# A change to a kernel

A Trainium2 kernel in raw Bass. Each change is traced through the code before it is run; then its result is given, and at the end why.

## The inputs

From the reference program:

~~~python
D_MODEL = 2048
BATCH = 1
SEQ = 256
DEPTH = 1
CHUNK = 64
HEAD_DIM = 64
N_HEADS_SWA = 16
N_KV_SWA = 4
N_HEADS_FOX = 16
WINDOW = 128
WINDOW_CHUNKS = WINDOW // CHUNK
Q_BLOCK = 128
ROPE_THETA = 10000.0
D_FF = 5632
CONV_W = 3
EPS = 1e-5
NEG_INF = -1e30
MIX_WIDTH = (N_HEADS_SWA + N_HEADS_FOX) * HEAD_DIM
SWA_Q = N_HEADS_SWA * HEAD_DIM
SWA_KV = N_KV_SWA * HEAD_DIM
FOX_W = N_HEADS_FOX * HEAD_DIM
IN_SPLITS = (SWA_Q, SWA_KV, SWA_KV, FOX_W, FOX_W, FOX_W, N_HEADS_FOX)
IN_WIDTH = SWA_Q + 2 * SWA_KV + 3 * FOX_W + N_HEADS_FOX
kernel_name = "hymba_swa_sink_fox_convffn"
_drawn_inputs = setup_inputs
def setup_inputs(seed: int = 0) -> dict:
    key = jax.random.key(seed)
    ks = jax.random.split(key, 14)
    f32 = jnp.float32
    x = jax.random.normal(ks[0], (BATCH, SEQ, D_MODEL), f32)
    norm_mix = 1.0 + 0.02 * jax.random.normal(ks[1], (DEPTH, D_MODEL), f32)
    w_in = jax.random.normal(ks[2], (DEPTH, D_MODEL, IN_WIDTH), f32) * D_MODEL ** -0.5
    sinks = 0.5 * jax.random.normal(ks[3], (DEPTH, N_HEADS_SWA), f32)
    b_f = jax.random.uniform(ks[4], (DEPTH, N_HEADS_FOX), f32, 1.0, 5.0)
    w_o = jax.random.normal(ks[5], (DEPTH, MIX_WIDTH, D_MODEL), f32) * MIX_WIDTH ** -0.5
    norm_ffn = 1.0 + 0.02 * jax.random.normal(ks[6], (DEPTH, D_MODEL), f32)
    w_up = jax.random.normal(ks[7], (DEPTH, D_MODEL, 2 * D_FF), f32) * D_MODEL ** -0.5
    conv_w = jax.random.normal(ks[8], (DEPTH, CONV_W, 2 * D_FF), f32) * CONV_W ** -0.5
    conv_b = 0.01 * jax.random.normal(ks[9], (DEPTH, 2 * D_FF), f32)
    w_down = jax.random.normal(ks[10], (DEPTH, D_FF, D_MODEL), f32) * D_FF ** -0.5
    norm_final = 1.0 + 0.02 * jax.random.normal(ks[11], (D_MODEL,), f32)
    return {"x": x, "norm_mix": norm_mix, "w_in": w_in, "sinks": sinks, "b_f": b_f,
            "w_o": w_o, "norm_ffn": norm_ffn, "w_up": w_up, "conv_w": conv_w,
            "conv_b": conv_b, "w_down": w_down, "norm_final": norm_final}
def setup_inputs(seed=0):
    import zlib
    import numpy as np
    out = dict(_drawn_inputs(seed))
    spreads = {}
    factors = {'norm_mix': 5.78, 'sinks': 8.0, 'norm_ffn': 3.85, 'conv_b': 8.0, 'norm_final': 2.909}
    for name, (base, spread) in spreads.items():
        noise = np.random.default_rng([zlib.crc32(name.encode()), seed]).standard_normal(out[name].shape)
        drawn = base * np.exp(spread * noise) if base else spread * noise
        out[name] = __import__('jax').numpy.asarray(drawn.astype(out[name].dtype))
    for name, factor in factors.items():
        out[name] = (out[name] * factor).astype(out[name].dtype)
    return out
~~~

## The kernel

This version passes the check below. Parts that the changes do not touch are left out, as marked.

~~~python
import numpy as np
import concourse.bass as bass
from concourse import mybir
from contextlib import ExitStack
F32 = mybir.dt.float32
R32 = mybir.dt.float32r
ALU = mybir.AluOpType
ACT = mybir.ActivationFunctionType
AX = mybir.AxisListType
P = 128
D = 2048
S = 256
KB = D // P
MT = S // P
HD = 64
NKV = 4
NH = 16
F = 5632
FB = F // P
EPS = 1e-5
QSCALE = HD ** -0.5
COL_QA, COL_KA, COL_VA = 0, 1024, 1280
# ... lines 23 to 29 stand in the diff
SLOT = 4 * VA_COLS
QUADS = 4
UP_STEPS = FB // 2
QUAD_STEPS = 8
UP_DVE_STEPS = 8
GROUPS = D // 512
DOWN_TILES = FB // 2
T_KA = 4
# ... lines 38 to 40 left out
PAIRS = KB // 2
# ... lines 42 to 46 left out
LAST = RING
# ... lines 48 to 50 left out
WO_LAST = [max(s for s, (g, _) in enumerate(WO_ORDER) if g == n) for n in range(GROUPS)]
WO_FIRST = [min(s for s, (g, _) in enumerate(WO_ORDER) if g == n) for n in range(GROUPS)]
# ... lines 53 to 56 left out
ACT_EXP = {15: 0, NEXT: 1}
DVE_NORM = {NEXT: 0, NEXT + 1: 1}
TURN_A = NEXT + 1
TURN = {NEXT + 2: 0, NEXT + 3: 1}
# ... lines 61 to 67 stand in the diff
    def loop(self, i, first, per):
        self.base, self.k = self.base + self.k - first * per, 0
        self.i, self.per = i, per
    def end(self, passes_end):
        assert self.k == self.per, f"steps per pass: {self.k}"
        self.base, self.k, self.i, self.per = self.base + passes_end * self.per, 0, 0, 0
    def done(self, ins):
        ins.then_inc(self.sem, 1)
        self.k += 1
    def wait(self):
        self.eng.wait_ge(self.sem, self.i * self.per + (self.base + self.k))
# ... lines 79 to 85 left out
def program(nc, x, norm_mix, w_in, sinks, b_f, w_o, norm_ffn, w_up, conv_w, conv_b, w_down, norm_final,
            ident_c, tri_c, mask_b_c, cos_c, sin_c, out):
    ctx = ExitStack()
    with ctx:
# ... lines 90 to 93 left out
        def sem(name):
            return ctx.enter_context(nc.semaphore(name))
        raw = sb("raw", [P, RING, SLOT])
        hi = sb("hi", [P, RING, SLOT], R32)
        lo = sb("lo", [P, RING, SLOT], R32)
        nat = sb("nat", [P, MT, D])
        act_at = sbuf.cursor
        act_split = sb("act_split", [P, 2, KB, S], R32)
        act_hi, act_lo = act_split[:, 0], act_split[:, 1]
        ident = sb("ident", [P, P])
# ... lines 104 to 130 left out
        nlf_hi = sb("nlf_hi", [P, MT, NH], R32)
        nlf_lo = sb("nlf_lo", [P, MT, NH], R32)
        nft = sb("nft", [NH, S])
        fcum = sb("fcum", [P, MT, NH])
# ... lines 135 to 139 left out
        bf_b = sb("bf_b", [P, NH])
# ... lines 141 to 145 left out
        tri = sb("tri", [P, S], R32)
        sbuf.cursor = key_bias_at
        key_bias = sb("key_bias", [P, NH, 384])
# ... lines 149 to 160 left out
        sbuf.cursor = act_at
        gfin = sb("gfin", [P, D])
        sq_out = sb("sq_out", [P, MT, 512])
        z_gain = sb("z_gain", [P, MT, 512])
# ... lines 165 to 171 stand in the diff
        up_banks = [[tr_ps[:, 0], tr_ps[:, 1]], [pj[:, 0], pj[:, 1]]]
        d_w = [sem(f"d_w{i}") for i in range(RING)]
        d_x = [sem(f"d_x{i}") for i in range(4)]
        d_bias = [sem(f"d_bias{i}") for i in range(4)]
# ... lines 176 to 181 stand in the diff
        half_s, kq_s, evac_d, evac_a = sem("half_s"), sem("kq_s"), sem("evac_d"), sem("evac_a")
        ones_s = sem("ones_s")
        rms1_root, rms1_done, diag_done, rms1_ps, r1b_done = (sem(n) for n in (
            "rms1_root", "rms1_done", "diag_done", "rms1_ps", "r1b_done"))
        f_abs, f_ln, nlf_s, fcum_ps, fcum_s, nft_ps, nft_s, nft_out, bias_s = (sem(n) for n in (
            "f_abs", "f_ln", "nlf_s", "fcum_ps", "fcum_s", "nft_ps", "nft_s", "nft_out",
            "bias_s"))
        tri_s, kta_s, swap_s, krope_s, nsink_s, quad_s, fq_s = (sem(n) for n in (
            "tri_s", "kta_s", "swap_s", "krope_s", "nsink_s", "quad_s", "fq_s"))
        va_s, never_s, sa_s, sf_s, maxa_s, expa_s, read_s, negmax_s, exp_s, proba_s, prob_s = (sem(n) for n in (
            "va_s", "never_s", "sa_s", "sf_s", "maxa_s", "expa_s", "read_s", "negmax_s", "exp_s", "proba_s", "prob_s"))
        pt_ps, pt_s, pv_s, mixhi_s, mixlo_s = (sem(n) for n in ("pt_ps", "pt_s", "pv_s", "mixhi_s", "mixlo_s"))
        y_s, yt_ps, yhi_s, ylo_s, ysq_s, y2_tot, y2_root, r2_s, diag2_s, r2_ps, r2b_s = (sem(n) for n in (
            "y_s", "yt_ps", "yhi_s", "ylo_s", "ysq_s", "y2_tot", "y2_root", "r2_s", "diag2_s", "r2_ps", "r2b_s"))
        pad_s, upr_s, u_s, c0_s, conv_s, silu_s, gated_s, ghi_s, glo_s = (sem(n) for n in (
            "pad_s", "upr_s", "u_s", "c0_s", "conv_s", "silu_s", "gated_s", "ghi_s", "glo_s"))
        z_s, zsq_s, z_tot, z_root, z_rms, fin_a, fin_d, part_s, last_s = (sem(n) for n in (
            "z_s", "zsq_s", "z_tot", "z_root", "z_rms", "fin_a", "fin_d", "part_s", "last_s"))
        nft_dram = nc.dram_tensor("nft_dram", (NH, S), F32).ap()
# ... lines 201 to 204 left out
        def narrow(t, slot):
            return t[:, slot, 0:TILE].rearrange("p (c n) -> p c n", c=4)
        def wide(t, slot):
            return t[:, slot, 0:TILE].rearrange("p (c n) -> p c n", c=2)
        def with_gates(t, slot):
            return t[:, slot].rearrange("p (c n) -> p c n", c=4)
        flat = prob[:]
        rows = flat[:, D:D + 5 * P].rearrange("p (j n) -> p j n", j=5)
# ... lines 213 to 217 left out
        sc_a = sc_ps[:].rearrange("p h (i n) -> p (h i) n", i=4)
# ... lines 219 to 230 left out
        g1 = cst[:, 0:KB]
        g2 = cst[:, KB:2 * KB]
        def tap(j, b, n=1):
            return cst[:, bass.ds(32 + 88 * j + b, n)]
        block = ctx.enter_context(nc.Block())
        @block.sync
        def _(sp):
            def load_x(c):
# ... lines 239 to 252 stand in the diff
                sp.wait_ge(lo_done, t - (RING - 1))
                sp.dma_start(dst, src).then_inc(d_w[slot], 16)
            def load_unit(t, w, col, kts=range(4)):
                for k, kt in enumerate(kts):
                    load(t + k, k, narrow(raw, k), w[kt][:, :, bass.ds(col, 256)])
            load_unit(T_KA, win, COL_KA, range(2))
            for dst, src in ((cos_t[:], cos_c), (sin_t[:], sin_c), (tri_f[:], tri_c), (mask_b[:], mask_b_c)):
                sp.dma_start(dst, src).then_inc(d_tab, 16)
            for k in range(2, 4):
                load(T_KA + k, k, narrow(raw, k), win[k][:, :, COL_KA:COL_KA + 256])
            with sp.Fori(0, QUADS) as j:
                for n, col in enumerate((COL_QA, COL_KF, COL_QF, COL_VF)):
                    load_unit(j * QUAD_TILES + (T_QUAD + 4 * n), win, j * 256 + col)
            for s, (n, pair) in enumerate(WO_ORDER):
                load(T_WO + s, s % RING, wide(raw, s % RING), wo[pair][:, :, n * 512:(n + 1) * 512])
            with sp.Fori(0, UP_STEPS) as i:
                load_unit(i * UP_TILES + T_UP, wup, i * 256)
                load_unit(i * UP_TILES + (T_UP + 4), wup, i * 256 + F)
            with sp.Fori(0, GROUPS // 2) as g:
                for k in range(2 * DOWN_TILES):
                    n, kt = divmod(k, DOWN_TILES)
                    load(g * (2 * DOWN_TILES) + (T_DOWN + k), k % RING, wide(raw, k % RING),
                         wdn[kt][:, :, bass.ds(g * 1024 + n * 512, 512)])
            for m in range(MT):
                for k in (1, 0, 2, 3):
                    if k == 0 and m == 1:
                        continue
                    if k == 0:
                        sp.wait_ge(fin_a, 1)
                    else:
                        sp.wait_ge(fin_d, 3 * m + k)
                    cols = slice(OUT_CUTS[k], OUT_CUTS[k + 1])
                    sp.dma_start(out[0, m * P:(m + 1) * P, cols], nat[:, m, cols]).then_inc(d_out, 16)
            sp.wait_ge(d_out, 128)
        @block.gpsimd
        def _(pool):
            pool.memset(ones[:], 1.0).then_inc(ones_s, 1)
            for j in range(3):
                pool.dma_start(rows[0:2 * FB, 1 + j], conv_w[0, j].rearrange("(b p) -> b p", p=P)).then_inc(d_cnv, 16)
            pool.dma_start(rows[0:2 * FB, 4], conv_b.rearrange("a (b p) -> (a b) p", p=P)).then_inc(d_cnv, 16)
            for dst, src in ((nsink[:, 0], sinks[0].partition_broadcast(P)), (nsink[:, 1], sinks[0].partition_broadcast(P)), (bf_b[:], b_f[0].partition_broadcast(P))):
                pool.dma_start(dst, src).then_inc(d_cst, 16)
            for c in range(4):
                pool.wait_ge(d_x[c], 32)
            pool.wait_ge(evac_a, 1)
            pool.wait_ge(va_s, 2)
            pool.wait_ge(nlf_s, 2)
            pool.wait_ge(fcum_s, 1)
# ... lines 301 to 306 left out
            pool.tensor_copy(fq[:], fcum[:, :, 0:4]).then_inc(fq_s, 1)
# ... lines 308 to 315 left out
            with pool.Fori(1, QUADS) as j:
                pool.wait_ge(mixlo_s, j * 2)
                copy_group_a(j)
                pool.tensor_copy(fq[:], fcum[:, :, bass.ds(j * 4, 4)]).then_inc(fq_s, 1)
            pool.wait_ge(mm_done, T_DOWN)
            pool.dma_start(gfin[:], norm_final.partition_broadcast(P)).then_inc(d_gf, 16)
# ... lines 322 to 335 stand in the diff
            for c in range(KB):
# ... lines 337 to 344 stand in the diff
                    i = o ^ 32
                    ins = act.activation(swap[o:o + 32].rearrange("p a n -> p (a n)"), part[i:i + 32], ACT.Copy, scale=scale)
                ins.then_inc(swap_s, 1)
            def cross_half(pair, dst):
                act.activation(dst[:], pj[:, 2 * pair:2 * pair + 2, S:2 * S], ACT.Copy).then_inc(half_s, 1)
# ... lines 350 to 366 stand in the diff
                    act.wait_ge(rms1_done, 1)
                    act.wait_ge(mm_done, 4)
                    for m in range(MT):
                        ins = act.activation(va[:, 2 * m], pj[:, m, 0:256], ACT.Copy, scale=r1c[:, m:m + 1])
                    ins.then_inc(evac_a, 1)
                if s == 1:
# ... lines 373 to 391 stand in the diff
                    for i in range(8):
                        act.activation(prob_a[:, i], sc_a[:, i], ACT.Exp, bias=stat_a[:, 0, i:i + 1],
                                       accum_out=stat_a[:, 1, i:i + 1])
                    act.activation(stat_a[:, 3], stat_a[:, 2], ACT.Exp).then_inc(expa_s, 1)
                if s in ACT_EXP:
                    p = ACT_EXP[s]
                    act.wait_ge(negmax_s, q * 2 + (p + 1))
                    for t, (c0, c1) in enumerate(((0, 128), (128, 384))):
                        for h in range(2):
                            pr = prob_f[:, p, h, c0:c1]
                            ins = act.activation(pr, pr, ACT.Exp, bias=stat_f[:, p, 0, 2 * t + h:2 * t + h + 1],
                                                 accum_out=stat_f[:, p, 1, 2 * t + h:2 * t + h + 1])
                    ins.then_inc(exp_s, 1)
                if s == TURN_A:
                    act.wait_ge(pt_ps, q * 3 + 1)
                    act.activation(prob_t[:, 0:1024].rearrange("p (h n) -> p h n", h=2), tr_ps[:], ACT.Copy).then_inc(pt_s, 1)
                if s in TURN:
                    p = TURN[s]
                    act.wait_ge(pt_ps, q * 3 + (p + 2))
                    act.activation(turned_f[:, p], tr_ps[:, :, 0:384], ACT.Copy).then_inc(pt_s, 1)
                if s == EVACUATE:
                    for n, chunk in enumerate((0, 8)):
                        act.wait_ge(pv_s, q * 2 + (n + 1))
                        act.activation(mix_hi[:, bass.ds(q * 2 + chunk, 2), :].rearrange("p a n -> p (a n)"), tr_ps[:, n],
                                       ACT.Copy).then_inc(mixhi_s, 1)
            def quad(j, attend):
                for s in range(QUAD_TILES):
                    if s in (8, 12):
                        act.wait_ge(mm_done, j * QUAD_TILES + (T_QUAD + s))
# ... lines 421 to 426 left out
                    split_hi(j * QUAD_TILES + (T_QUAD + s + LEAD), (s + LEAD) % RING)
                    if s == 4:
                        act.wait_ge(mm_done, j * QUAD_TILES + (T_QUAD + 4))
# ... lines 430 to 439 left out
                    elif s == 2:
                        act.wait_ge(krope_s, 1)
                        for h in range(2):
                            for e in range(2):
# ... lines 444 to 449 stand in the diff
                        act.activation(cst[:, 2 * KB:384], tr_ps[:, 1, 128:480], ACT.Copy).then_inc(cst_c, 1)
                    elif s == 3:
                        act.activation(small[:, 24:25], eps, ACT.Exp)
                    attention(s, j)
                    if s == 15:
                        act.wait_ge(mm_done, j * QUAD_TILES + (T_QUAD + 16))
                        values(pj[:, 2], vf)
# ... lines 457 to 459 left out
            def y_squares(n):
                if n > 0:
                    act.wait_ge(ysq_s, MT * n)
                for m in range(MT):
                    act.wait_ge(y_s, 2 * n + m + 1)
                    act.activation(ysq[:, m], nat[:, m, n * 512:(n + 1) * 512], ACT.Square,
                                   accum_out=ss2[:, m, n:n + 1]).then_inc(ysq_s, 1)
            def y_hi(n):
                for b in range(4):
# ... lines 469 to 471 left out
                    act.activation(act_hi[:, k], yt_banks[b // 2][:, (b % 2) * S:(b % 2 + 1) * S], ACT.Copy,
                                   scale=g2[:, k:k + 1]).then_inc(yhi_s, 1)
            for s, (n, pair) in enumerate(WO_ORDER):
# ... lines 475 to 480 left out
            def up_step(i, first):
                for s in range(UP_TILES):
# ... lines 483 to 486 left out
                    if first and s == 1:
                        act.wait_ge(y2_tot, 1)
                        act.activation(root2, tot2, ACT.Sqrt, bias=eps, scale=1.0 / D).then_inc(y2_root, 1)
                    if first and s == 3:
                        act.wait_ge(r2_ps, 1)
                        act.activation(r2b[:], pj[:, 2, 0:S], ACT.Copy).then_inc(r2b_s, 1)
                    if s in (3, 7):
                        v = s // 4
                        act.wait_ge(mm_done, i * UP_TILES + (T_UP + s + 1))
                        for b in range(2):
                            act.activation(up_r[:, b], up_banks[v][b][:, S:2 * S], ACT.Copy).then_inc(upr_s, 1)
                        split_hi(i * UP_TILES + (T_UP + s + RING), s % RING)
                        for b in range(2):
                            act.wait_ge(u_s, i * 4 + (2 * v + b + 1))
                            act.activation(conv_o[:, v, b], ub[:, v, b, 2:S + 2], ACT.Identity,
                                           scale=tap(2, i * 2 + (b + v * FB)), bias=tap(3, i * 2 + (b + v * FB))).then_inc(c0_s, 1)
# ... lines 503 to 507 left out
                    if s == 7:
                        for b in range(2):
                            act.wait_ge(gated_s, i * 2 + (b + 1))
                            act.activation(g_hi[:, bass.ds(i * 2 + b, 1), :].rearrange("p a n -> p (a n)"), silu[:, b],
                                           ACT.Copy).then_inc(ghi_s, 1)
# ... lines 513 to 515 left out
            def squares(n):
                if n > 0:
                    act.wait_ge(zsq_s, n)
                for m in range(MT):
                    act.wait_ge(z_s, 2 * n + (m + 5))
                    ins = act.activation(sq_out[:, m], nat[:, m, n * 512:(n + 1) * 512], ACT.Square,
                                         accum_out=ss3[:, m, n:n + 1])
                ins.then_inc(zsq_s, 1)
            for t in range(GROUPS * DOWN_TILES):
                if t == 3:
                    act.activation(small[:, 24:25], eps, ACT.Sqrt)
                if 0 < t and T_DOWN + t + LEAD < T_END:
                    split_hi(T_DOWN + t + LEAD, (t + LEAD) % RING)
# ... lines 529 to 531 left out
            for m in range(MT):
                act.wait_ge(z_s, 2 * 3 + m + 5)
                act.activation(sq_out[:, m], nat[:, m, 3 * 512:D], ACT.Square, accum_out=ss3[:, m, 3:4]).then_inc(zsq_s, 1)
                act.wait_ge(zsq_s, 4 + m)
                act.activation(root3[:, m:m + 1], ss3[:, m, 3:4], ACT.Sqrt, bias=part3[:, m:m + 1],
                               scale=1.0 / D).then_inc(z_root, 1)
                act.wait_ge(z_rms, m + 4)
                act.activation(nat[:, m, 0:OUT_CUTS[1]], nat[:, m, 0:OUT_CUTS[1]], ACT.Copy,
                               scale=r3[:, m:m + 1]).then_inc(fin_a, 1)
            act.wait_ge(fin_a, 2)
            act.dma_start(out[0, P:2 * P, 0:OUT_CUTS[1]], nat[:, 1, 0:OUT_CUTS[1]]).then_inc(d_out, 16)
        @block.vector
        def _(dve):
# ... lines 545 to 574 stand in the diff
                dve.wait_ge(half_s, n)
                dve.tensor_tensor(dst[:], dst[:], pj[:, 2 * pair:2 * pair + 2, 0:S], ALU.add).then_inc(evac_d, 1)
                dve.wait_ge(evac_d, n)
            def rope(dst, scale):
                st.done(dve.scalar_tensor_tensor(rope_a[:], rope_a[:], scale,
# ... lines 580 to 583 left out
            for s in range(4):
                split_lo(T_KA + s + LEAD, (s + LEAD) % RING)
                if s == 1:
                    dve.wait_ge(evac_a, 1)
                    for m in range(MT):
                        st.done(dve.scalar_tensor_tensor(fg[:, 0, m], pj[:, m, 256:VA_COLS], r1c[:, m:m + 1],
                                                         bf_b[:], ALU.mult, ALU.add))
# ... lines 591 to 596 stand in the diff
                    st.wait()
# ... lines 598 to 604 stand in the diff
                    st.wait()
                if s == 3:
                    join_halves(1, rope_a, 1)
            def attention(s, q):
                if s == SOFTMAX:
# ... lines 610 to 616 left out
                    dve.tensor_tensor(stat_a[:, 2], stat_a[:, 0], nsv, ALU.subtract).then_inc(maxa_s, 1)
                for p in range(2) if s == SOFTMAX else ():
# ... lines 619 to 622 left out
                    for t, (c0, c1) in enumerate(((0, 128), (128, 384))):
# ... lines 624 to 641 left out
                if s in DVE_NORM:
# ... lines 643 to 646 left out
                    for t, (c0, c1) in enumerate(((0, 128), (128, 384))):
                        pr = prob_f[:, p, :, c0:c1]
# ... lines 649 to 651 left out
                if s == EVACUATE:
                    for n, chunk in enumerate((0, 8)):
                        dve.wait_ge(mixhi_s, q * 2 + (n + 1))
                        mh = mix_hi[:, bass.ds(q * 2 + chunk, 2), :].rearrange("p a n -> p (a n)").bitcast(F32)
                        dve.tensor_tensor(mix_lo[:, bass.ds(q * 2 + chunk, 2), :].rearrange("p a n -> p (a n)"), tr_ps[:, n], mh,
                                          ALU.subtract).then_inc(mixlo_s, 1)
            def quad(j, attend):
                for s in range(QUAD_TILES):
                    if s in (8, 12):
                        pair, dst, scale = (1, kf, 1.0) if s == 8 else (0, qf, QSCALE)
# ... lines 662 to 698 left out
            def y_lo(n):
                for b in range(4):
# ... lines 701 to 703 left out
                    dve.scalar_tensor_tensor(act_lo[:, k], yt_banks[b // 2][:, (b % 2) * S:(b % 2 + 1) * S],
                                             g2[:, k:k + 1], act_hi[:, k].bitcast(F32), ALU.mult,
                                             ALU.subtract).then_inc(ylo_s, 1)
            for s, (n, pair) in enumerate(WO_ORDER):
                split_lo(T_WO + s + LEAD, (s + LEAD) % RING)
                attention(s + NEXT, QUADS - 1)
                if s in WO_LAST:
                    dve.wait_ge(mm_done, T_WO + s + 1)
# ... lines 712 to 714 left out
            def up_step(i, first):
                if not first:
                    st.loop(i, 1, UP_DVE_STEPS)
                for s in range(UP_TILES):
# ... lines 719 to 724 left out
                    if first and s == 1:
# ... lines 726 to 730 left out
                        for m in range(MT):
                            dve.tensor_scalar(diag2[:, m], ident[:], r2c[:, m:m + 1], None, ALU.mult).then_inc(diag2_s, 1)
# ... lines 733 to 770 left out
            def make_z(n, tiles):
                bank = sc_ps if n % 2 == 0 else tr_ps
                for m in tiles:
                    dve.tensor_tensor(nat[:, m, n * 512:(n + 1) * 512], bank[:, m],
                                      nat[:, m, n * 512:(n + 1) * 512], ALU.add).then_inc(z_s, 1)
# ... lines 776 to 781 left out
            for t in range(GROUPS * DOWN_TILES):
# ... lines 783 to 785 left out
                if kt == DOWN_TILES - 1 and n < 3:
                    dve.wait_ge(mm_done, T_DOWN + t + 1)
# ... lines 788 to 796 left out
            for m in range(MT):
# ... lines 798 to 800 left out
                st.done(dve.tensor_tensor(z_gain[:, m], nat[:, m, 3 * 512:D], gfin[:, 3 * 512:D], ALU.mult))
# ... lines 802 to 805 left out
                for c0, c1 in zip(OUT_CUTS[1:3], OUT_CUTS[2:4]):
                    dve.tensor_scalar(nat[:, m, c0:c1], nat[:, m, c0:c1], r3[:, m:m + 1], None, ALU.mult).then_inc(fin_d, 1)
                dve.wait_ge(zsq_s, 4 + m)
                dve.tensor_scalar(nat[:, m, 3 * 512:D], z_gain[:, m], r3[:, m:m + 1], None, ALU.mult).then_inc(fin_d, 1)
        @block.tensor
        def _(pe):
            pe.wait_ge(ones_s, 1)
            def warm(count):
                for n in range(count):
                    pe.matmul(tr_ps[:, 0, 0:P], ones[:], ones[:], start=True, stop=True)
            warm(WARM)
# ... lines 817 to 837 stand in the diff
                return pe.matmul(dst, a_lo, b_hi, start=False, stop=True, skip_group_check=True)
            def features(t, slot, pair, kt, first):
                pe.wait_ge(lo_done, t + 1)
                wh, wl = narrow(hi, slot), narrow(lo, slot)
                for c in range(4):
                    k = 4 * kt + c
                    for b in range(2):
                        bank = pj[:, 2 * pair + b]
                        pe.matmul(bank.rearrange("p (a n) -> p a n", a=2), wh[:, c, b * P:(b + 1) * P], act_split[:, :, k, :],
                                  start=first and c == 0, stop=False, skip_group_check=True)
                        ins = pe.matmul(bank[:, 0:S], wl[:, c, b * P:(b + 1) * P], act_hi[:, k], start=False, stop=True,
                                        skip_group_check=True)
                ins.then_inc(mm_done, 1)
            def tokens(t, slot, bank, kt, first, scores_ready):
                pe.wait_ge(lo_done, t + 1)
                wh, wl = narrow(hi, slot), narrow(lo, slot)
                for c in range(4):
                    for m in range(MT):
                        k = 4 * kt + c
                        if c == 3 and m == 1 and kt == PE_SCORES % 4:
                            scores_ready()
                        ins = mm3(bank[:, m * S:(m + 1) * S], act_hi[:, k, m * P:(m + 1) * P],
                                  act_lo[:, k, m * P:(m + 1) * P], wh[:, c], wl[:, c],
# ... lines 861 to 878 stand in the diff
                    pe.wait_ge(ones_s, 1)
                    pe.wait_ge(diag_done, 2)
# ... lines 881 to 896 stand in the diff
                pe.wait_ge(evac_d, j * 3 + 4)
                pe.wait_ge(kq_s, j * 2 + 2)
                if attend:
# ... lines 900 to 902 left out
                else:
                    pe.wait_ge(never_s, 1)
                    pe.wait_ge(cst_c, 2)
            def scores_a():
                for g, chunks, keys in ((0, (0, 3), (0, 128)), (1, (1, 2), (0, 64))):
                    for p in range(2):
                        for c in range(2):
                            for h in range(2):
                                half, c0 = slice(h * HD, (h + 1) * HD), g * 256 + p * P
                                n = 64 if chunks[c] == 0 else P
                                ins = pe.matmul(sc_ps[c * 64:c * 64 + 64, h, c0:c0 + n],
                                                qa[half, p, chunks[c] * 64:chunks[c] * 64 + 64],
                                                kq[half, keys[c]:keys[c] + n], start=g == 0 and p == 0, stop=True,
                                                skip_group_check=True)
# ... lines 917 to 935 left out
            def values_fox(q):
                pe.wait_ge(evac_a, q + 2)
                for p in range(2):
                    for k in range(2):
                        for h in range(2):
                            i = p * 2 + h
                            ins = pe.matmul(tr_ps[h * HD:(h + 1) * HD, 1, p * S + k * P:(p + 1) * S], vf[:, k, i * HD:(i + 1) * HD],
                                            turned_f[:, p, h, k * S:S + k * P], start=p == 0 and k == 0, stop=k == 1,
                                            skip_group_check=True)
                ins.then_inc(pv_s, 1)
            def attention(s, q):
                if s == TURN_A:
                    pe.wait_ge(proba_s, q + 1)
                    for i in range(8):
                        ins = pe.transpose(tr_ps[:, i // 4, i % 4 * P:(i % 4 + 1) * P], prob_a[:, i], ident[:])
                    ins.then_inc(pt_ps, 1)
                if s in TURN:
# ... lines 953 to 955 left out
                    for h in range(2):
                        for c in range(3):
                            ins = pe.transpose(tr_ps[:, h, c * P:(c + 1) * P], prob_f[:, p, h, c * P:(c + 1) * P], ident[:])
# ... lines 959 to 962 left out
            def quad(j, attend):
                for s in range(QUAD_TILES):
                    n, kt = divmod(s, 4)
                    if kt == 0:
                        if n == 0:
                            if attend:
                                pe.wait_ge(evac_d, j * 3 + 1)
                                pe.wait_ge(read_s, j * 2)
                            else:
                                pe.wait_ge(evac_a, 1)
                        if n == 1:
                            if attend:
                                pe.wait_ge(evac_a, j + 1)
                            else:
                                pe.wait_ge(evac_d, 1)
                        if n == 2:
# ... lines 979 to 983 left out
                        features(t, kt, n % 2, kt, kt == 0)
                    else:
                        tokens(t, kt, pj[:, 2], kt, kt == 0, lambda: scores_ready(j, attend))
# ... lines 987 to 998 stand in the diff
                    if s == PE_SCORES:
                        scores_a()
                        scores_fox(0)
# ... lines 1002 to 1005 left out
            def turn_y(n):
                if n > 0:
                    pe.wait_ge(ylo_s, 4 * n)
                for b in range(4):
                    for m in range(MT):
# ... lines 1011 to 1013 left out
                        ins = pe.transpose(yt_banks[b // 2][:, o:o + P], nat[:, m, k * P:(k + 1) * P], ident[:])
                    if b % 2 == 1:
                        ins.then_inc(yt_ps, 1)
            for s, (n, pair) in enumerate(WO_ORDER):
# ... lines 1018 to 1028 left out
                pe.wait_ge(lo_done, T_WO + s + 1)
# ... lines 1030 to 1035 left out
                ins.then_inc(mm_done, 1)
# ... lines 1037 to 1041 left out
            def up_step(i, first):
                for s in range(UP_TILES):
# ... lines 1044 to 1052 left out
                    pe.wait_ge(lo_done, i * UP_TILES + (T_UP + s + 1))
# ... lines 1054 to 1061 left out
                    ins.then_inc(mm_done, 1)
# ... lines 1063 to 1072 left out
            def down(n, kt, tiles):
                bank = sc_ps if n % 2 == 0 else tr_ps
                slot = (n * DOWN_TILES + kt) % RING
# ... lines 1076 to 1082 left out
            for n in range(GROUPS):
                for kt in range(DOWN_TILES - (LAST if n == 3 else 0)):
# ... lines 1085 to 1088 left out
                    pe.wait_ge(lo_done, T_DOWN + n * DOWN_TILES + kt + 1)
                    down(n, kt, range(MT)).then_inc(mm_done, 1)
            for m in range(MT):
                for kt in range(DOWN_TILES - LAST, DOWN_TILES):
                    if m == 0:
                        pe.wait_ge(lo_done, T_DOWN + 3 * DOWN_TILES + kt + 1)
                    ins = down(3, kt, [m])
                ins.then_inc(last_s, 1)
def constants():
# ... lines 1098 to 1101 left out
    tri = np.triu(np.ones((P, P), np.float32))
    q, k = np.arange(P)[:, None], np.arange(S)[None, :]
    def mask(valid):
        both = np.concatenate([valid(q, k[:, :P]), valid(q + P, k)], axis=1)
# ... lines 1106 to 1125 left out
~~~

## The check

Each version is built for the chip and then run in the instruction-level simulator with its race detector on. The run must end, and the outputs must be finite and agree with the reference within bounds. A version can fail by a data race, a semaphore race, a deadlock, NaN or inf, wrong values, a read of memory that it has not written, or a refusal by the build. The simulator fills memory that was never written with NaN and refuses most reads of bytes that still belong to an earlier tile. The race detector takes semaphore waits and drains, with what follows from them, as order. Queue order serves between TensorE's matmuls and transposes, except in the row-tile case below; on another engine it does not order a compute instruction's write after an earlier compute instruction's read, whatever the distance. It also counts as data races, when nothing orders them, two engines on one PSUM bank and 32-partition quadrant, reads included; two matmuls from different row tiles of one tiling mode into one bank and quadrant; and two Pool instructions in which different Q7 cores both read or both write the same 16 partitions, the cores being counted from each operand's start partition. A wait on an engine's compute instruction covers its earlier compute instructions. Most reads of SBUF or PSUM bytes last written under another tensor's name are refused, padding included.

## Change 1, to the kernel above

~~~diff
--- before.py
+++ after.py
@@ -23,7 +23,7 @@
 COL_QF, COL_KF, COL_VF, COL_F = 1536, 2560, 3584, 4608
 RING = 4
 WARM = 8
-WARM_AGAIN = (6, 3)
+WARM_AGAIN = 6
 LEAD = 3
 TILE = 1024
 VA_COLS = 256 + NH
@@ -61,7 +61,7 @@
 PE_VALUES = NEXT + 4
 EVACUATE = NEXT + 5
 BIAS_SLOTS = [6, 9, 10, 11]
-X_THEN = [3, 7, 11]
+X_TURN_AFTER = 1
 class Steps:
     def __init__(self, eng, sem):
         self.eng, self.sem, self.base, self.k, self.i, self.per = eng, sem, 0, 0, 0, 0
@@ -165,7 +165,7 @@
         pj = ps("pj", [P, 4, 512])
         sc_ps = ps("sc_ps", [P, 2, 512])
         tr_ps = ps("tr_ps", [P, 2, 512])
-        x_banks = [pj[:, 0], pj[:, 1], pj[:, 2], sc_ps[:, 0], sc_ps[:, 1], tr_ps[:, 0], tr_ps[:, 1], pj[:, 3]]
+        x_banks = [pj[:, 2], sc_ps[:, 0], sc_ps[:, 1], tr_ps[:, 1], tr_ps[:, 0], pj[:, 3], pj[:, 2], sc_ps[:, 0]]
         wo_banks = [(sc_ps[:, 0], sc_ps[:, 1]), (pj[:, 1], pj[:, 2])]
         yt_banks = (pj[:, 3], pj[:, 0])
         fox_banks = [(tr_ps[:, 0], tr_ps[:, 1]), (pj[:, 3], pj[:, 0])]
@@ -176,6 +176,7 @@
         d_id, d_nrm, d_cnv, d_cst, d_tab, d_gf, d_out = (sem(n) for n in (
             "d_id", "d_nrm", "d_cnv", "d_cst", "d_tab", "d_gf", "d_out"))
         hi_done, lo_done, mm_done = sem("hi_done"), sem("lo_done"), sem("mm_done")
+        hi_part, lo_part = sem("hi_part"), sem("lo_part")
         act_step, dve_step, pool_step = sem("act_step"), sem("dve_step"), sem("pool_step")
         cst_t, cst_c = sem("cst_t"), sem("cst_c")
         x_t, xhi, xlo = sem("x_t"), sem("xhi"), sem("xlo")
@@ -239,14 +240,8 @@
                 for m in range(MT):
                     sp.dma_start(nat[:, m, c * 512:(c + 1) * 512],
                                  x[0, m * P:(m + 1) * P, c * 512:(c + 1) * 512]).then_inc(d_x[c], 16)
-            load_x(0)
-            sp.dma_start(rows[0:KB, 0], norm_mix.rearrange("a (b p) -> (a b) p", p=P)).then_inc(d_nrm, 16)
             for c in range(4):
-                if c == 1:
-                    load_x(1)
-                    load_x(2)
-                if c == 2:
-                    load_x(3)
+                load_x(c)
                 sp.dma_start(with_gates(raw, c)[:, :, 0:256], win[c][:, :, COL_VA:COL_VA + 256]).then_inc(d_w[c], 16)
                 sp.dma_start(with_gates(raw, c)[:, :, 256:VA_COLS], win[c][:, :, COL_F:COL_F + NH]).then_inc(d_w[c], 16)
             def load(t, slot, dst, src):
@@ -322,14 +317,17 @@
         @block.scalar
         def _(act):
             act.dma_start(ident[:], ident_c).then_inc(d_id, 16)
+            act.dma_start(rows[0:KB, 0], norm_mix.rearrange("a (b p) -> (a b) p", p=P)).then_inc(d_nrm, 16)
             act.dma_start(rows[KB:2 * KB, 0], norm_ffn.rearrange("a (b p) -> (a b) p", p=P)).then_inc(d_nrm, 16)
             st = Steps(act, act_step)
             def split_hi(t, slot):
                 act.wait_ge(d_w[slot], (t - slot) * (16 // RING) + 32)
-                if not (isinstance(t, int) and t < RING):
-                    act.wait_ge(mm_done, t - (RING - 1))
-                n = SLOT if isinstance(t, int) and t < T_KA else TILE
-                act.activation(hi[:, slot, 0:n], raw[:, slot, 0:n], ACT.Copy).then_inc(hi_done, 1)
+                act.wait_ge(mm_done, t - (RING - 1))
+                act.activation(hi[:, slot, 0:TILE], raw[:, slot, 0:TILE], ACT.Copy).then_inc(hi_done, 1)
+            def split_hi_part(t, c):
+                act.wait_ge(d_w[t], 32)
+                ins = act.activation(with_gates(hi, t)[:, c], with_gates(raw, t)[:, c], ACT.Copy)
+                ins.then_inc(hi_done if c == 3 else hi_part, 1)
             act.wait_ge(cst_t, 1)
             act.activation(cst[:, 0:2 * KB], pj[:, 3, 0:2 * KB], ACT.Copy).then_inc(cst_c, 1)
             act.wait_ge(cst_c, 1)
@@ -337,8 +335,9 @@
                 act.wait_ge(x_t, c // 2 + 1)
                 act.activation(act_hi[:, c], x_banks[c // 2][:, (c % 2) * S:(c % 2 + 1) * S], ACT.Copy,
                                scale=g1[:, c:c + 1]).then_inc(xhi, 1)
-                if c in X_THEN:
-                    split_hi(X_THEN.index(c), X_THEN.index(c))
+                if c % 2 == 1:
+                    split_hi_part(c // 4, c % 4 - 1)
+                    split_hi_part(c // 4, c % 4)
             def rope_swap(scale):
                 part = rope_a[:].rearrange("p a n -> p (a n)")
                 for o in range(0, P, 32):
@@ -350,17 +349,17 @@
             def values(bank, dst):
                 act.activation(dst[:, 0], bank[:, 0:S], ACT.Copy, scale=r1c[:, 0:1])
                 act.activation(dst[:, 1], bank[:, S:2 * S], ACT.Copy, scale=r1c[:, 1:2]).then_inc(evac_a, 1)
-            split_hi(3, 3)
-            act.wait_ge(d_x[3], 32)
+            for c in range(4):
+                act.wait_ge(d_x[c], 32)
             for m in range(MT):
+                split_hi(4 + m, m)
                 if m > 0:
                     st.wait()
                 st.done(act.activation(flat[:, 0:D], nat[:, m, :], ACT.Square, accum_out=ss1[:, m:m + 1]))
-                split_hi(4 + m, m)
+            split_hi(6, 2)
             act.wait_ge(pad_s, 1)
             st.wait()
             act.activation(root1, ss1, ACT.Sqrt, bias=eps, scale=1.0 / D).then_inc(rms1_root, 1)
-            split_hi(6, 2)
             for s in range(4):
                 split_hi(T_KA + s + LEAD, (s + LEAD) % RING)
                 if s == 0:
@@ -373,19 +372,16 @@
                     act.wait_ge(evac_a, 1)
                     act.activation(va[0:64, 1], va[64:128, 0], ACT.Copy).then_inc(va_s, 1)
                     act.activation(va[64:128, 1], va[0:64, 2], ACT.Copy).then_inc(va_s, 1)
+                if s == 2:
                     act.wait_ge(f_abs, 1)
                     st.done(act.activation(fg[:, 2], fg[:, 1], ACT.Exp, scale=-1.0))
                     st.wait()
                     act.activation(fg[:, 3], fg[:, 2], ACT.Ln, bias=1.0).then_inc(f_ln, 1)
-                if s == 2:
                     act.wait_ge(rms1_ps, 1)
                     act.activation(r1b[:], sc_ps[:, 0, 0:S], ACT.Copy).then_inc(r1b_done, 1)
                 if s == 3:
                     act.wait_ge(mm_done, T_KA + 4)
                     cross_half(1, rope_a)
-                    act.wait_ge(fcum_ps, 1)
-                    act.activation(fcum[:].rearrange("p a n -> p (a n)"), tr_ps[:, 0, 0:MT * NH], ACT.Copy,
-                                   scale=-1.0).then_inc(fcum_s, 1)
             def attention(s, q):
                 if s == SOFTMAX:
                     act.wait_ge(maxa_s, q + 1)
@@ -444,6 +440,9 @@
                                 act.activation(kta[h * 64:h * 64 + 64, e::2, :], qa[e * 64:e * 64 + 64],
                                                ACT.Copy).then_inc(kta_s, 1)
                     elif s == 1:
+                        act.wait_ge(fcum_ps, 1)
+                        act.activation(fcum[:].rearrange("p a n -> p (a n)"), tr_ps[:, 0, 0:MT * NH], ACT.Copy,
+                                       scale=-1.0).then_inc(fcum_s, 1)
                         act.wait_ge(nft_ps, 1)
                         act.activation(nft[:], sc_ps[0:NH, 1, 0:S], ACT.Copy).then_inc(nft_s, 1)
                         act.wait_ge(cst_t, 2)
@@ -545,30 +544,37 @@
             st = Steps(dve, dve_step)
             def split_lo(t, slot):
                 dve.wait_ge(hi_done, t + 1)
-                n = SLOT if isinstance(t, int) and t < T_KA else TILE
-                dve.tensor_tensor(lo[:, slot, 0:n], raw[:, slot, 0:n], hi[:, slot, 0:n].bitcast(F32),
+                dve.tensor_tensor(lo[:, slot, 0:TILE], raw[:, slot, 0:TILE], hi[:, slot, 0:TILE].bitcast(F32),
                                   ALU.subtract).then_inc(lo_done, 1)
+            def split_lo_part(t, c):
+                if c == 3:
+                    dve.wait_ge(hi_done, t + 1)
+                else:
+                    dve.wait_ge(hi_part, 3 * t + c + 1)
+                ins = dve.tensor_tensor(with_gates(lo, t)[:, c], with_gates(raw, t)[:, c], with_gates(hi, t)[:, c].bitcast(F32),
+                                        ALU.subtract)
+                ins.then_inc(lo_done if c == 3 else lo_part, 1)
             dve.memset(small[:, 92:93], 0.0).then_inc(z_s, 4)
             dve.memset(eps, EPS).then_inc(pad_s, 1)
             dve.wait_ge(cst_c, 1)
             for c in range(KB):
-                dve.wait_ge(xhi, c // 2 * 2 + 2)
+                dve.wait_ge(xhi, c + 1)
                 dve.scalar_tensor_tensor(act_lo[:, c], x_banks[c // 2][:, (c % 2) * S:(c % 2 + 1) * S], g1[:, c:c + 1],
                                          act_hi[:, c].bitcast(F32), ALU.mult, ALU.subtract).then_inc(xlo, 1)
-                if c in X_THEN:
-                    split_lo(X_THEN.index(c), X_THEN.index(c))
-            split_lo(3, 3)
+                if c % 2 == 1:
+                    split_lo_part(c // 4, c % 4 - 1)
+                    split_lo_part(c // 4, c % 4)
             dve.wait_ge(d_cst, 48)
             dve.tensor_scalar(nsink[:], nsink[:], -1.0, None, ALU.mult).then_inc(nsink_s, 1)
             split_lo(4, 0)
             split_lo(5, 1)
+            split_lo(6, 2)
             dve.wait_ge(rms1_root, 1)
             dve.reciprocal(r1c, root1).then_inc(rms1_done, 1)
             dve.wait_ge(rms1_done, 1)
             dve.wait_ge(d_id, 16)
             for m in range(MT):
                 dve.tensor_scalar(diag[:, m], ident[:], r1c[:, m:m + 1], None, ALU.mult).then_inc(diag_done, 1)
-            split_lo(6, 2)
             dve.wait_ge(d_tab, 64)
             dve.tensor_copy(tri[:], tri_f[:]).then_inc(tri_s, 1)
             def join_halves(pair, dst, n):
@@ -591,6 +597,7 @@
                     st.wait()
                     dve.scalar_tensor_tensor(fg[:, 1], fg[:, 0], -1.0, fg[:, 0], ALU.mult, ALU.max).then_inc(f_abs, 1)
                     st.done(dve.tensor_scalar(fg[:, 4], fg[:, 0], 0.0, None, ALU.min))
+                if s == 2:
                     dve.wait_ge(f_ln, 1)
                     st.wait()
                     st.done(dve.tensor_tensor(fg[:, 5], fg[:, 3], fg[:, 4], ALU.subtract))
@@ -598,7 +605,6 @@
                     dve.tensor_copy(nlf_hi[:], fg[:, 5]).then_inc(nlf_s, 1)
                     dve.wait_ge(nlf_s, 1)
                     dve.tensor_tensor(nlf_lo[:], fg[:, 5], nlf_hi[:].bitcast(F32), ALU.subtract).then_inc(nlf_s, 1)
-                if s == 2:
                     dve.wait_ge(r1b_done, 1)
                     st.done(dve.tensor_tensor(cos_r[:], cos_t[:], r1b[:], ALU.mult))
                     st.done(dve.tensor_tensor(sin_r[:], sin_t[:], r1b[:], ALU.mult))
@@ -817,21 +823,24 @@
             pe.wait_ge(d_id, 16)
             def turn_x_pair(pr):
                 pe.wait_ge(d_x[pr // 2], 32)
+                if pr == 5:
+                    pe.wait_ge(cst_c, 1)
+                if pr == 6:
+                    pe.wait_ge(xlo, 2)
                 if pr == 7:
-                    pe.wait_ge(cst_c, 1)
+                    pe.wait_ge(xlo, 4)
                 for b in range(2):
                     for m in range(MT):
                         o = b * S + m * P
                         c = 2 * pr + b
                         ins = pe.transpose(x_banks[pr][:, o:o + P], nat[:, m, c * P:(c + 1) * P], ident[:])
                 ins.then_inc(x_t, 1)
-            for pr in range(4):
+            for pr in range(2):
                 turn_x_pair(pr)
                 if pr == 0:
                     pe.wait_ge(d_nrm, 32)
                     pe.transpose(pj[:, 3, 0:2 * KB], rows[0:2 * KB, 0, :], ident[0:2 * KB, 0:2 * KB]).then_inc(cst_t, 1)
-                if pr in (1, 3):
-                    warm(WARM_AGAIN[pr // 2])
+            warm(WARM_AGAIN)
             def mm3(dst, a_hi, a_lo, b_hi, b_lo, start=False):
                 pe.matmul(dst, a_hi, b_hi, start=start, stop=False, skip_group_check=True)
                 pe.matmul(dst, a_hi, b_lo, start=False, stop=False, skip_group_check=True)
@@ -861,18 +870,21 @@
                                   start=first and c == 0 and m == 0)
                 ins.then_inc(mm_done, 1)
             for kt in range(4):
-                pe.wait_ge(lo_done, kt + 1)
                 wh, wl = with_gates(hi, kt), with_gates(lo, kt)
                 for c in range(4):
                     k = 4 * kt + c
-                    pe.wait_ge(xlo, k + 1 if k else 4)
+                    pe.wait_ge(xlo, k + 1)
+                    if c == 3:
+                        pe.wait_ge(lo_done, kt + 1)
+                    else:
+                        pe.wait_ge(lo_part, 3 * kt + c + 1)
                     for m in range(MT):
                         ins = mm3(pj[:, m, 0:VA_COLS], act_hi[:, k, m * P:(m + 1) * P],
                                   act_lo[:, k, m * P:(m + 1) * P], wh[:, c], wl[:, c], start=k == 0)
+                    if c == X_TURN_AFTER and kt < 3:
+                        for pr in (2 * kt + 2, 2 * kt + 3):
+                            turn_x_pair(pr)
                 ins.then_inc(mm_done, 1)
-                if kt == 0:
-                    for pr in range(4, 8):
-                        turn_x_pair(pr)
             for kt in range(4):
                 features(T_KA + kt, kt, 1, kt, kt == 0)
                 if kt == 2:
@@ -881,16 +893,6 @@
                     for m in range(MT):
                         ins = pe.matmul(sc_ps[:, 0, m * P:(m + 1) * P], ones[:], diag[:, m], start=True, stop=True)
                     ins.then_inc(rms1_ps, 1)
-                if kt == 3:
-                    pe.wait_ge(nlf_s, 2)
-                    pe.wait_ge(tri_s, 1)
-                    for m in range(MT):
-                        for k in range(m + 1):
-                            t0 = 0 if k == m else P
-                            for n, part in enumerate((nlf_hi, nlf_lo)):
-                                ins = pe.matmul(tr_ps[:, 0, m * NH:(m + 1) * NH], tri[:, t0:t0 + P], part[:, k],
-                                                start=m == 0 and k == 0 and n == 0, stop=True, skip_group_check=True)
-                    ins.then_inc(fcum_ps, 1)
             def scores_ready(j, attend):
                 pe.wait_ge(quad_s, j + 1)
                 pe.wait_ge(krope_s, j + 2)
@@ -987,12 +989,20 @@
                     if attend:
                         attention(s + NEXT, j - 1)
                     elif s == 1:
+                        pe.wait_ge(nlf_s, 2)
+                        pe.wait_ge(tri_s, 1)
+                        for m in range(MT):
+                            for k in range(m + 1):
+                                t0 = 0 if k == m else P
+                                for n, part in enumerate((nlf_hi, nlf_lo)):
+                                    ins = pe.matmul(tr_ps[:, 0, m * NH:(m + 1) * NH], tri[:, t0:t0 + P], part[:, k],
+                                                    start=m == 0 and k == 0 and n == 0, stop=True, skip_group_check=True)
+                        ins.then_inc(fcum_ps, 1)
                         for n, c0, c1 in ((0, 0, S), (1, P, S)):
                             ins = pe.matmul(sc_ps[0:NH, 1, c0:c1], fg[:, 5, n], tri_f[:, 0:c1 - c0], start=n == 0,
                                             stop=n == 1, skip_group_check=True)
                         ins.then_inc(nft_ps, 1)
                         pe.wait_ge(d_cnv, 64)
-                        pe.wait_ge(fcum_s, 1)
                         for k in range(4):
                             ins = pe.transpose(tr_ps[:, 1, 128 + 88 * k:216 + 88 * k], rows[0:88, 1 + k, :], ident[0:88, 0:88])
                         ins.then_inc(cst_t, 1)
~~~

### Trace

1. Hunks in order.
 - `WARM_AGAIN` becomes 6, and `X_TURN_AFTER = 1` replaces `X_THEN`.
 - `x_banks` becomes pj2, sc0, sc1, tr1, tr0, pj3, pj2, sc0. pj0 and pj1 leave the list, and pj2 and sc0 occur twice.
 - Semaphores `hi_part` and `lo_part` are new.
 - SP: `load_x(c)` is interleaved with the weight loads, and the `norm_mix` load moves to the ACT queue.
 - ACT: `split_hi_part` is used for tiles 0 to 3. The `Square` passes and the splits of 4 to 6 are reordered, the gate Exp/Ln moves to s == 2, and the `fcum` copy moves to quad 0, s == 1.
 - DVE: `split_lo_part` is new. The wait in the x loop changes from `c // 2 * 2 + 2` to `c + 1`. `split_lo(6, 2)` moves up, and the gate tail moves to s == 2.
 - PE: `turn_x_pair` gains waits for pr 5, 6 and 7. Pairs 2 to 7 are turned inside the value projection, per-chunk waits appear there, and the `fcum` matmuls move into quad 0.

2. Bank reuse by PE. Pair 6 rewrites pj2 after `pe.wait_ge(xlo, 2)`, and pair 0 owned chunks 0 and 1. `xlo` 2 means DVE finished chunk 1, which waited `xhi` 2, so ACT is covered too. Pair 7 rewrites sc0 after `xlo` 4, and pair 1 owned chunks 2 and 3, so this holds the same way. Pair 5 writes pj3 after `cst_c` 1, which is raised by the ACT copy out of pj3. Pair 4 writes tr0, where only warm matmuls of the same PE wrote before, in queue order. All of these are ordered.

3. Could the new interleaving deadlock?
 - PE turns pairs 0 and 1 (`x_t` 2), then kt 0, c 0 needs `xlo` 1 and `lo_part` 1. ACT does chunks 0 and 1, then parts (0,0) and (0,1). DVE follows, giving `xlo` 2 and `lo_part` 2.
 - After c == 1, PE turns pairs 2 and 3. c = 2 needs `xlo` 3 and `lo_part` 3. c = 3 needs `xlo` 4 and `lo_done` 1. Chunks 2 and 3 needed only `x_t` 2.
 - kt 1: k = 4 needs `xlo` 5, hence `x_t` 3, which is already issued. After k = 5 come pairs 4 and 5.
 - kt 2: k = 8 needs `x_t` 5. After k = 9 come pairs 6 and 7, whose waits of 2 and 4 are past.
 - kt 3: k = 15 needs `xlo` 16 and `lo_done` 4.
 No cycle shows.

4. Part counts. Tile t gives three `hi_part` increments (c = 0, 1, 2) and one `hi_done` (c = 3). DVE waits `3 * t + c + 1`: tile 0 gives 1, 2, 3, and tile 3 gives 10, 11, 12. One engine raises each in order, so the values match. `with_gates` covers all 272 columns of each of the four chunks, so each tile is fully written before the matmul reads it.

5. Weight slot reuse. The reload of raw slot 0 waits `lo_done` 1, which is raised by DVE's part c = 3 and covers its earlier parts and, through `hi_part` and `hi_done`, ACT's reads. `split_hi(4, 0)` waits `d_w[0]` at 4*4+32 = 48, which is 32 plus the one new DMA. It also waits `mm_done` 1 before it overwrites hi slot 0. `split_lo(4, 0)` follows `hi_done` 5 and is covered by that wait as well. Fine.

6. Two engines reading one x bank. ACT runs, for each c, `act.wait_ge(x_t, c // 2 + 1)` and then the activation on `x_banks[c // 2][:, (c % 2) * S:...]`, raising `xhi`. DVE now runs `dve.wait_ge(xhi, c + 1)` and then `scalar_tensor_tensor` on the same bank and half. Chunks 0 and 1 share pj2, columns 0:256 and 256:512, one 2 KiB bank. Does anything separate DVE's chunk 0 from ACT's chunk 1?
 - ACT: chunk 0 raises `xhi` to 1. For c = 0 the test `c % 2 == 1` is false, so no split comes between. ACT waits `x_t` 1, already met, and reads pj2 columns 256:512.
 - DVE: on `xhi` 1 it reads pj2 columns 0:256.
 - ACT has no wait on `xlo` in this loop, and DVE does not wait for `xhi` 2 before chunk 0.
 The two reads are therefore unordered, on all 128 partitions of one bank. The old line waited `xhi` 2 for chunk 0, so both ACT reads of the bank were done first. That wait is gone.

7. Does the same hold later? For c = 4 DVE starts at `xhi` 5 while ACT's chunk 5 reads the other half of sc1. For c = 14 DVE starts at `xhi` 15 beside ACT's chunk 15 on sc0. Odd chunks are safe, since ACT then moves to another bank. All eight even chunks are exposed. The Trainium skill's PSUM page says ScalarE-read with VectorE-read on one bank and quadrant raises `PSUM_COLLISION` even at disjoint columns, with mostly wrong data for the readers. Disjoint halves do not excuse it.

8. Value projection banks. PE writes pj0 and pj1 while ACT and DVE read only pj2, pj3, sc and tr banks, so no conflict arises. The later `features` into pj2 and pj3 come after `xlo` 16. The rms broadcast into sc0 follows the same wait.

9. Gate tail. On ACT at s == 2: `f_abs`, Exp, Ln. On DVE at s == 2: `f_ln`, then `nlf_s`, then `r1b_done`. ACT raises `f_ln` before it waits `rms1_ps`, and PE raises that in kt 2 without needing `nlf_s`. No cycle.

10. `fcum` in quad 0. PE at s == 1 waits `nlf_s` 2 and `tri_s` 1, then writes tr0, whose last x readers (pair 4) finished by `xlo` 10. ACT copies after `fcum_ps` 1. The following transposes write tr1 only, so dropping the `fcum_s` wait exposes nothing on tr0. Pool still waits `fcum_s` 1 before copying `fcum`.

11. `norm_mix` and `norm_ffn` both increment `d_nrm` by 16 from the ACT queue, and PE waits for the full 32. The target rows are disjoint.

12. Weighing. Steps 2 to 5 and 8 to 11 close. Step 6 leaves a PSUM bank shared by ACT and DVE with no ordering, from the first chunk on and on every schedule. The forecast is a data race reported on pj2 early in the run.

Verdict before the run: it fails with a data race (chance of passing: 3 in 100).

### Result

The version failed with a data race.

~~~text
PsumBankConflict: PSUM bank conflict (core 0): DVE READ(pj) and the earlier Activation READ(pj) both use PSUM bank 2, partitions 0-31, and nothing orders them: the earlier instruction is Activation instruction #6 and engine DVE is only synchronized with Activation instructions through #5.
Prior Instruction I-863 : ACT Activation wait:S[x_t]>=1 out=[dt.float32r@act_split_53_set+256:[[8192, 128], [1, 256]]] in=[dt.float32@pj_set+1280:[[2048, 128], [1, 256]], 0, dt.float32@cst_56_set+1:[[384, 128], [1, 1]], 0] func=ActivationFunctionType.Copy  update:S[xhi]++1
Current Instruction I-1910 : DVE TensorScalarPtr wait:S[xhi]>=1 out=[dt.float32r@act_split_53_set+4096:[[8192, 128], [1, 256]]] in=[dt.float32@pj_set+1024:[[2048, 128], [1, 256]], dt.float32@cst_56_set:[[384, 128], [1, 1]], dt.float32@act_split_53_set:[[8192, 128], [1, 256]]] op0=AluOpType.mult reverse0=False op1=AluOpType.subtract reverse1=False apply_transpose=False is_tensor_scalar_addr=False is_scalar_tensor_tensor=True is_tensor_tensor_scan=False negate_second_output=False  update:S[xlo]++1
~~~

## Trying a fix

Step 6 found this fault. DVE I-1910 reads `pj` at +1024, chunk 0, on `xhi` >= 1; ACT I-863 reads +1280, chunk 1, in PSUM bank 2 and is Activation #6, beyond the #5 covered. DVE must wait for both reads of each pair.

~~~diff
--- before.py
+++ after.py
@@ -559,5 +559,5 @@
             dve.wait_ge(cst_c, 1)
             for c in range(KB):
-                dve.wait_ge(xhi, c + 1)
+                dve.wait_ge(xhi, c // 2 * 2 + 2)
                 dve.scalar_tensor_tensor(act_lo[:, c], x_banks[c // 2][:, (c % 2) * S:(c % 2 + 1) * S], g1[:, c:c + 1],
                                          act_hi[:, c].bitcast(F32), ALU.mult, ALU.subtract).then_inc(xlo, 1)
~~~

For an even chunk DVE now waits until ACT has read both halves of the bank, and ACT's next read is in another bank. PE issues both chunks of a pair before it raises `x_t`, and ACT needs no DVE result between them, so no cycle arises. The counts of `xlo`, `hi_part` and `lo_part` stay. The remaining risk is a second fault in the moved gate tail or `fcum` part, where left-out lines may share memory. Chance of passing: 88 in 100.

The patched version failed with a data race.

~~~text
PsumBankConflict: PSUM bank conflict (core 0): PE WRITE(pj) and the earlier DVE READ(pj) both use PSUM bank 0, partitions 0-31, and nothing orders them: the earlier instruction is DVE instruction #45 and engine PE is only synchronized with DVE instructions through #44. Two engines may not access one 2048-byte PSUM bank within the same 32-partition quadrant at the same time, reads included and whether or not their bytes overlap (here partitions 0-127 on DVE and 0-127 on PE): the bank is one single-ported RAM per partition and the hardware does not arbitrate. On trn2 the NEFF runs to completion and NRT reports TRAINIUM_NC_ERROR_TYPE_PSUM_COLLISION (NRT_EXEC_COMPLETED_WITH_ERR, code 1004), a colliding read can return corrupted data and a colliding Activation or DVE write is mostly dropped; measured for every pairing of a PE write, an Activation read or write and a DVE read or write in one block, clean across quadrants and across banks. Order the two with a semaphore wait, or put them on different banks. (neuron-cc's scheduler fences such pairs, in a pass concourse does not run; Tile ser
~~~

### A second try, on top of the first

The first fault is gone, and one that it hid now shows. The earlier access is DVE #45. Counting printed DVE instructions, the split at s == 1 is #44, and the gate read of `pj[:, 0, 256:VA_COLS]` into `fg[:, 0, 0]` is #45. PE's next write there is quad 0, n == 0: `features` on pair 0 waits `evac_a` 1 and `lo_done` 9, and tile 8's split is #44. The old kt == 3 block waited `nlf_s` 2 before the quad; the change moved that wait to quad 0, s == 1, after the write. The m == 1 read of bank 1, #46, is exposed too. PE needs a wait past #46. `f_abs` 1 is the first printed signal after both reads; `nlf_s` 2 would also hold PE for ACT's Exp and Ln. The message is cut after `Tile ser`.

~~~diff
--- before.py
+++ after.py
@@ -973,4 +973,5 @@
                             else:
                                 pe.wait_ge(evac_a, 1)
+                                pe.wait_ge(f_abs, 1)
                         if n == 1:
                             if attend:
~~~

`f_abs` comes after both bank reads on DVE, so its count of 1 covers pj0 and pj1 before `features` writes them. DVE reaches it with `evac_a` 1 and `hi_done` 9, which rests on `mm_done` 5, all earlier than quad 0, so no cycle arises. ACT's reads are covered by `evac_a` 1. What remains is another order that the moved `nlf_s` or dropped `fcum_s` wait gave, perhaps for overlaid memory in left-out lines. Chance of passing: 81 in 100.

The patched version passed the check.

The pass confirms both waits together; no run tried `f_abs` alone. Both races are cured. The pair wait undoes `c + 1` and gives up DVE's even chunk beside ACT's odd one. The second try calls `f_abs` "the first printed signal after both reads", but `st.done(` raises `dve_step` at each read. Its `lo_done` 9 and DVE count rest on left-out lines.

## Why change 1 failed

Two rules decide the case; the messages and the Trainium skill's PSUM page give both.

Two engines on one bank and quadrant conflict even when both only read, and even at disjoint columns. Before the change `dve.wait_ge(xhi, c // 2 * 2 + 2)` held DVE until ACT had read both chunks of a pair.

A TensorE write conflicts with a VectorE read in the same way. `evac_a` 1 lets DVE's gate reads start, so it cannot tell PE that they have ended. Before the change `pe.wait_ge(nlf_s, 2)` in the kt == 3 block stood between those reads and quad 0.

A chip would be exposed as well: that page measured both pairings raising `PSUM_COLLISION`, with mostly wrong data for the readers when the accesses overlap in time. This kernel was not run on a chip.

The trace in hindsight. The forecast was right. Step 6 decided it, and step 7 extends it to all eight even chunks. Steps 2, 3 and 5 hold, and so do the counts of step 4, the cycle check of step 9 and the order on tr0 in step 10. The last clause of step 4 is false as written: PE reads chunk c once that chunk's part is done, before the later chunks of the tile are written. What the waits on `lo_part` and `lo_done` give is that each chunk is written before its own matmuls read it, and that is enough.

Step 8 is where the trace fell short, and step 12 counts it as closed. It looks for readers of pj0 and pj1 during the value projection only and stops at the later `features` into pj2 and pj3. It leaves out DVE's gate reads of `pj[:, m, 256:VA_COLS]` and the `features` of quad 0 that write pj0 and pj1. Steps 9 and 10 follow the moved `nlf_s` wait without asking which reads it had protected. The second run reported that race on bank 0, and the patched version passed with `pe.wait_ge(f_abs, 1)` there.

To carry over. When a consumer's wait on another engine is loosened from pairs to single items, check whether the producer's next PSUM access is in the same bank and quadrant as the consumer's current one, even if both only read and the columns are disjoint. When a block with a wait is moved later, list which older reads and writes that wait also protected.
